# A change to a kernel

A Trainium2 kernel in Tile. Each change is traced through the code before it is run; then its result is given, and at the end why.

## The inputs

From the reference program:

~~~python
D_MODEL = 1024
BATCH = 1
SEQ = 1024
DEPTH = 1
MIX_WIDTH = D_MODEL
N_MIXERS = 4
GROUP_WIDTH = MIX_WIDTH // N_MIXERS
ATT_HEADS = 4
ATT_VDIM = GROUP_WIDTH // ATT_HEADS
ATT_QK = ATT_VDIM // 2
Q_BLOCK = 128
CONV_WIDTH = 31
CONV_GROUPS = 4
FNET_GROUPS = 4
SGU_CHUNK = 128
SGU_GROUPS = 4
D_FF = 4 * D_MODEL
EPS = 1e-6
A_COLS = 3 * GROUP_WIDTH
B_COLS = 2 * GROUP_WIDTH
C_COLS = GROUP_WIDTH
D_COLS = 2 * GROUP_WIDTH
IN_COLS = A_COLS + B_COLS + C_COLS + D_COLS
kernel_name = "hybrid_parallel_mixer_encoder"
_first_inputs = setup_inputs
_narrow_inputs = setup_inputs
~~~

The reference program's inputs, by name, type and shape:

~~~text
x: float32 [1, 1024, 1024]
norm1_g: float32 [1, 1024]
w_in: float32 [1, 1024, 2048]
lam_q1: float32 [1, 32]
lam_k1: float32 [1, 32]
lam_q2: float32 [1, 32]
lam_k2: float32 [1, 32]
subln_g: float32 [1, 64]
conv_dw_w: float32 [1, 31, 256]
conv_dw_b: float32 [1, 256]
conv_ln_g: float32 [1, 256]
conv_ln_b: float32 [1, 256]
conv_pw_w: float32 [1, 256, 256]
conv_pw_b: float32 [1, 256]
fnet_w: float32 [1, 4, 64, 64]
fnet_b: float32 [1, 256]
sgu_ln_g: float32 [1, 256]
sgu_ln_b: float32 [1, 256]
sgu_w: float32 [1, 4, 128, 128]
sgu_b: float32 [1, 4, 128]
w_out: float32 [1, 1024, 1024]
norm2_g: float32 [1, 1024]
w_up: float32 [1, 1024, 4096]
w_down: float32 [1, 4096, 1024]
final_g: float32 [1024]
~~~

## The kernel

This version passes the check below.

~~~python
import math
from contextlib import ExitStack
import numpy as np
import concourse.bass as bass
import concourse.tile as tile
from concourse import mybir
from concourse.masks import make_identity
F32 = mybir.dt.float32
F32R = mybir.dt.float32r
BF16 = mybir.dt.bfloat16
AF = mybir.ActivationFunctionType
ALU = mybir.AluOpType
AX = mybir.AxisListType
PSUM = bass.MemoryType.PSUM
DRAM = bass.MemoryType.DRAM
P = 128
S = 1024
D = 1024
NB = 8
HEADS = 4
TAPS = 31
PAD = 15
DFF = 4096
EPS = 1e-6
SCALE = 32 ** -0.5
LAM_INIT = 0.8 - 0.6 * math.exp(-0.3 * 0)
HALF = math.sqrt(0.5)
NVEC = 77
class Trunk:
    def __init__(self, ctx, tc, io):
        self.tc, self.nc, self.io = tc, tc.nc, io
        self.sb = ctx.enter_context(tc.tile_pool(name="sb", bufs=1))
        self.ps = ctx.enter_context(tc.tile_pool(name="ps", bufs=1, space=PSUM))
        self.dr = ctx.enter_context(tc.tile_pool(name="dr", bufs=1, space=DRAM))
        self.n = 0
        self.turn = 0
        self.wturn = 0
        self.shared = False
        self.ticks = 0
        self.side = {}
        self.fillers = []
    def t(self, tag, shape, dt=F32, bufs=1):
        self.n += 1
        return self.sb.tile(shape, dt, tag=tag, name=f"{tag}_{self.n}", bufs=bufs)
    def big(self):
        self.n += 1
        return self.ps.tile([P, 1024], F32, tag="big", name=f"big_{self.n}", bufs=2)
    def sm(self, tag="tr"):
        self.n += 1
        return self.ps.tile([P, 512], F32, tag=tag, name=f"{tag}_{self.n}", bufs=2 if tag == "tr" else 1)
    def bank(self, tags):
        self.turn += 1
        return self.sm(tags[self.turn % len(tags)])
    def small(self, w, bufs=8):
        return self.t(f"c{w}", [P, w], F32, bufs=bufs)
    def at(self, tick, *fns):
        self.side.setdefault(tick, []).extend(fns)
    def tick(self):
        for f in self.side.pop(self.ticks, []):
            f()
        self.ticks += 1
    def fill(self, n=1):
        for _ in range(n):
            if self.fillers:
                self.fillers.pop(0)()
    def mm(self, *a, **k):
        self.tc.keep_in_program_order(self.nc.tensor.matmul(*a, **k))
    def tr(self, out, in_):
        self.tc.keep_in_program_order(self.nc.tensor.transpose(out, in_, self.ident))
    def split(self, src, hi, lo, eng=None):
        self.nc.scalar.copy(hi, src)
        (eng or self.nc.vector).tensor_tensor(lo, src, hi.bitcast(F32), op=ALU.subtract)
    def mm3(self, out, lh, ll, rh, rl, start, stop):
        self.mm(out, lh, rh, start=start, stop=False)
        self.mm(out, lh, rl, start=False, stop=False)
        self.mm(out, ll, rh, start=False, stop=stop)
    def power(self, out, in_, w):
        self.nc.gpsimd.tensor_tensor(out, in_, self.mhalf[:, :w], op=ALU.pow)
    def rstd_of(self, ss, n, w=1):
        v = self.small(w)
        self.nc.vector.tensor_scalar(v, ss, 1.0 / n, EPS, op0=ALU.mult, op1=ALU.add)
        r = self.small(w)
        self.power(r, v, w)
        return r
    def biased(self, src, b, hi, lo):
        self.nc.scalar.activation(hi, src, AF.Identity, bias=b)
        self.nc.vector.scalar_tensor_tensor(lo, src, b, hi.bitcast(F32), op0=ALU.add, op1=ALU.subtract)
    def wslots(self):
        if not self.shared:
            self.wturn ^= 1
        return [f"W{4 * self.wturn + x}" for x in range(4)]
    def weights(self, dram, j):
        slots = self.wslots()
        w = []
        for h in range(2):
            hi = self.t(slots[h], [P, 4, 256], F32R)
            lo = self.t(slots[2 + h], [P, 4, 256], F32R)
            st = self.t("stg", [P, 4, 256], F32, bufs=3)
            self.nc.sync.dma_start(st, dram[j, :, 4 * h:4 * h + 4, :])
            self.split(st, hi, lo, self.nc.gpsimd)
            w += [(hi[:, k, :], lo[:, k, :]) for k in range(4)]
        return w
    def constants(self):
        nc, io = self.nc, self.io
        self.ident = self.t("ident", [P, P])
        make_identity(nc, self.ident)
        self.mhalf = self.t("mhalf", [P, 32])
        nc.vector.memset(self.mhalf, -0.5)
        self.vec = self.t("vec", [P, NVEC])
        nc.sync.dma_start(self.vec, io["vec"])
        self.identb = self.t("identb", [P, P], BF16)
        nc.vector.tensor_copy(self.identb, self.ident)
        self.fold = self.t("fold", [P, 64])
        nc.vector.tensor_copy(self.fold[0:64], self.ident[0:64, 0:64])
        nc.vector.tensor_copy(self.fold[64:128], self.ident[64:128, 64:128])
        self.diag = self.t("diag", [P, HEADS, P], BF16)
        nc.gpsimd.dma_start(self.diag, io["diag"])
        v = self.vec
        self.dw_w = [v[:, 0:31], v[:, 31:62]]
        self.dw_b = [v[:, 62 + i:63 + i] for i in range(2)]
        self.ln_g = [v[:, 64 + i:65 + i] for i in range(2)]
        self.ln_b = [v[:, 66 + i:67 + i] for i in range(2)]
        self.pw_b = [v[:, 68 + i:69 + i] for i in range(2)]
        self.fn_b = [v[:, 70 + i:71 + i] for i in range(2)]
        self.subln = v[:, 72:73]
        self.sgu_b = [v[:, 73 + i:74 + i] for i in range(4)]
        self.qst = self.dr.tile([8, 112, S], F32, name="qst", tag="qst")
        self.kst = self.dr.tile([8, 112, S], F32, name="kst", tag="kst")
        self.vst = self.dr.tile([HEADS, P, NB, P], F32, name="vst", tag="vst")
    def bias_rows(self):
        for m in range(8):
            self.nc.sync.dma_start(self.qst[m, 96:112, :], self.io["qbias"][m // 2])
            self.nc.sync.dma_start(self.kst[m, 96:112, :], self.io["kbias"])
    def lam(self):
        nc, io = self.nc, self.io
        lv = self.t("lamv", [P, 4, 32])
        nc.sync.dma_start(lv, io["lamv"].partition_broadcast(P))
        nc.vector.tensor_tensor(lv[:, 0:2, :], lv[:, 0:2, :], lv[:, 2:4, :], op=ALU.mult)
        d = self.small(2)
        nc.vector.tensor_reduce(d, lv[:, 0:2, :], axis=AX.X, op=ALU.add)
        e = self.small(2)
        nc.scalar.activation(e, d, AF.Exp)
        self.neglam = self.t("neglam", [P, 1])
        nc.vector.tensor_scalar(self.neglam, e[:, 1:2], -LAM_INIT, None, op0=ALU.add)
        nc.vector.tensor_tensor(self.neglam, self.neglam, e[:, 0:1], op=ALU.subtract)
    def norm(self, xt, xn, gain):
        nc = self.nc
        ss = self.small(1)
        nc.scalar.activation(xn, xt, AF.Square, accum_out=ss)
        r = self.rstd_of(ss, D)
        nc.vector.scalar_tensor_tensor(xn, xt, r, gain, op0=ALU.mult, op1=ALU.mult)
    def transpose_in(self, xn, tb, ks, banks):
        ts = slice(tb * P, (tb + len(xn)) * P)
        for k in ks:
            pt = self.bank(banks)
            for i, x in enumerate(xn):
                self.tr(pt[:, i * P:(i + 1) * P], x[:, k * P:(k + 1) * P])
            self.split(pt[:, :len(xn) * P], self.xh[k][:, ts], self.xl[k][:, ts])
    def columns(self):
        w = self.ahead
        if self.groups:
            self.ahead = self.weights(self.io["w_in"], self.groups.pop(0))
        return w
    def cols_transposed(self, w, j):
        out = self.big()
        cs = slice(j * P, j * P + P)
        for h in range(2):
            ts = slice(512 * h, 512 * h + 512)
            for k in range(8):
                self.mm3(out[:, ts], w[k][0][:, cs], w[k][1][:, cs], self.xh[k][:, ts], self.xl[k][:, ts], k == 0, k == 7)
                if k % 4 == 3:
                    self.tick()
        return out
    def cols_tokens(self, w, tb):
        out = self.sm()[:, 0:256]
        ts = slice(tb * P, tb * P + P)
        for k in range(8):
            self.mm3(out, self.xh[k][:, ts], self.xl[k][:, ts], w[k][0], w[k][1], k == 0, k == 7)
        return out
    def phase_x(self):
        nc, io = self.nc, self.io
        self.xh = [self.t(f"X{k}", [P, S], F32R) for k in range(8)]
        self.xl = [self.t(f"X{8 + k}", [P, S], F32R) for k in range(8)]
        gain = self.t("gain", [P, D])
        nc.sync.dma_start(gain, io["norm1_g"].partition_broadcast(P))
        xt = [self.t(f"T{tb}", [P, D]) for tb in range(NB)]
        xn = [self.t(f"T{8 + tb}", [P, D]) for tb in range(NB)]
        for tb in range(NB):
            nc.sync.dma_start(xt[tb], io["x"][tb * P:(tb + 1) * P, :])
        banks = ("av", "fl")
        for g in (0, 2, 4, 6):
            for tb in range(g, g + 2):
                self.norm(xt[tb], xn[tb], gain)
            self.transpose_in(xn[g:g + 2], g, range(8), banks)
            if g == 2:
                self.mixer_d_start()
            if g >= 2:
                for tb in (g - 2, g - 1):
                    self.mixer_d_v(tb)
        for tb in (6, 7):
            self.mixer_d_v(tb)
    def mixer_d_start(self):
        nc, io = self.nc, self.io
        self.sgugb = self.t("stg", [P, 2, 256], F32, bufs=3)
        nc.sync.dma_start(self.sgugb, io["sgu_gb"].partition_broadcast(P))
        self.dw = self.columns()
        self.dv = [self.t(f"T{17 + h}", [P, 4, 256]) for h in range(2)]
        self.vh = [self.t(("T19", "T20")[h], [P, 4, 256], F32R) for h in range(2)]
        self.vl = [self.t(f"T{16 - 16 * h}", [P, 4, 256], F32R) for h in range(2)]
    def mixer_d_v(self, tb):
        nc, gb = self.nc, self.sgugb
        pt = self.cols_tokens(self.dw, tb)
        self.tick()
        vt = self.dv[tb // 4][:, tb % 4, :]
        nc.scalar.copy(vt, pt)
        st6 = self.small(6)
        nc.vector.bn_stats(st6, vt)
        mv = self.small(2)
        nc.vector.bn_aggr(mv, st6)
        var = self.small(1)
        nc.vector.tensor_scalar(var, mv[:, 1:2], EPS, None, op0=ALU.add)
        r = self.small(1)
        self.power(r, var, 1)
        nc.vector.tensor_scalar(vt, vt, mv[:, 0:1], r, op0=ALU.subtract, op1=ALU.mult)
        nc.gpsimd.tensor_tensor(vt, vt, gb[:, 0, :], op=ALU.mult)
        nc.gpsimd.tensor_tensor(vt, vt, gb[:, 1, :], op=ALU.add)
        self.split(vt, self.vh[tb // 4][:, tb % 4, :], self.vl[tb // 4][:, tb % 4, :])
    def mixer_d_u(self):
        w = self.columns()
        self.u = [self.t(f"T{7 + h}", [P, 4, 256]) for h in range(2)]
        for tb in range(NB):
            pt = self.cols_tokens(w, tb)
            self.nc.scalar.copy(self.u[tb // 4][:, tb % 4, :], pt)
            self.tick()
    def mixer_d_load(self):
        nc, io = self.nc, self.io
        self.sguw = self.t("T15", [P, 2, 4, P], F32R)
        st = self.t("stg", [P, 4, P], F32, bufs=3)
        nc.sync.dma_start(st, io["sgu_wT"])
        self.split(st, self.sguw[:, 0], self.sguw[:, 1])
    def mixer_d_gate(self, g):
        nc = self.nc
        pt = self.bank(("av", "fl"))
        ps = pt.rearrange("p (n c) -> p n c", n=8)
        gs = slice(64 * g, 64 * g + 64)
        for h in range(2):
            self.mm3(ps[:, 4 * h:4 * h + 4, :], self.sguw[:, 0, g, :], self.sguw[:, 1, g, :],
                     self.vh[h][:, :, gs], self.vl[h][:, :, gs], True, True)
        for h in range(2):
            ug = self.u[h][:, :, gs]
            nc.vector.scalar_tensor_tensor(ug, ps[:, 4 * h:4 * h + 4, :], self.sgu_b[g], ug, op0=ALU.add, op1=ALU.mult)
    def mixer_d_out(self, c, h):
        if c == h == 0:
            tags = ["T17", "T18", "T5", "T6"]
            self.yd = [[self.t(tags[2 * i + x], [P, S], F32R) for x in range(2)] for i in range(2)]
        pt = self.bank(("av", "fl"))
        for i in range(4):
            self.tr(pt[:, i * P:(i + 1) * P], self.u[h][:, i, c * P:(c + 1) * P])
        ts = slice(512 * h, 512 * h + 512)
        self.split(pt, self.yd[c][0][:, ts], self.yd[c][1][:, ts])
    def mixer_b_cols(self):
        nc = self.nc
        w = self.columns()
        sig = [self.t(f"T{13 + c}", [P, S]) for c in range(2)]
        for c in range(2):
            g = self.cols_transposed(w, c)
            nc.scalar.activation(sig[c], g, AF.Sigmoid)
        w = self.columns()
        self.z, self.acc = [], []
        for c in range(2):
            z = self.t(f"T{1 + c}", [P, S + 2 * PAD])
            nc.gpsimd.memset(z[:, 0:PAD], 0.0)
            nc.gpsimd.memset(z[:, PAD + S:], 0.0)
            a = self.cols_transposed(w, c)
            nc.vector.tensor_tensor(z[:, PAD:PAD + S], a, sig[c], op=ALU.mult)
            self.z.append(z)
    def conv_tap(self, c, j):
        nc, z = self.nc, self.z[c]
        if j == 0:
            self.acc.append(self.t(f"T{3 + c}", [P, S]))
            nc.vector.tensor_scalar(self.acc[c], z[:, 0:S], self.dw_w[c][:, 0:1], self.dw_b[c], op0=ALU.mult, op1=ALU.add)
        else:
            nc.vector.scalar_tensor_tensor(self.acc[c], z[:, j:j + S], self.dw_w[c][:, j:j + 1], self.acc[c],
                                           op0=ALU.mult, op1=ALU.add)
    def mixer_b_load(self):
        nc, io = self.nc, self.io
        self.pw = self.t("T1", [P, 2, 2, 256], F32R)
        st = self.t("stg", [P, 2, 256], F32, bufs=3)
        nc.sync.dma_start(st, io["conv_pw_w"])
        self.split(st, self.pw[:, 0], self.pw[:, 1])
    def mixer_b_norm(self, q):
        nc = self.nc
        if q == 0:
            self.xc = [self.t(("T0", "T16")[h], [P, 4, 256]) for h in range(2)]
            self.sq = self.t("T2", [P, 2, 2, 256])
        pt = self.sm("av")
        for i in range(2):
            for c in range(2):
                tb = 2 * q + i
                self.tr(pt[:, (2 * i + c) * P:(2 * i + c + 1) * P], self.acc[c][:, tb * P:(tb + 1) * P])
        pv = pt.rearrange("p (n c) -> p n c", c=64)
        mu = self.small(8)
        nc.vector.tensor_reduce(mu, pv, axis=AX.X, op=ALU.add)
        nc.vector.tensor_scalar(mu, mu, 1.0 / 64, None, op0=ALU.mult)
        x = self.xc[q // 2][:, 2 * (q % 2):2 * (q % 2) + 2, :].rearrange("p i (g c) -> p (i g) c", c=64)
        nc.vector.tensor_tensor(x, pv, mu.unsqueeze(2).broadcast_to([P, 8, 64]), op=ALU.subtract)
        s2 = self.sq[:, q % 2].rearrange("p i (g c) -> p (i g) c", c=64)
        nc.scalar.activation(s2, x, AF.Square)
        var = self.small(8)
        nc.vector.tensor_reduce(var, s2, axis=AX.X, op=ALU.add)
        rs = self.rstd_of(var, 64, 8)
        nc.vector.tensor_tensor(x, x, rs.unsqueeze(2).broadcast_to([P, 8, 64]), op=ALU.mult)
    def mixer_b_silu(self, c, h):
        nc = self.nc
        if c == h == 0:
            self.zh = [self.t(f"T{12 + i}", [P, S], F32R) for i in range(2)]
            self.zl = [self.t(f"T{3 + i}", [P, S], F32R) for i in range(2)]
        pt = self.bank(("av", "fl"))
        for i in range(4):
            self.tr(pt[:, i * P:(i + 1) * P], self.xc[h][:, i, c * P:(c + 1) * P])
        z2 = self.sq.rearrange("p a b c -> p (a b c)")[:, 512 * (c % 2):512 * (c % 2) + 512]
        nc.scalar.activation(z2, pt, AF.Silu, bias=self.ln_b[c], scale=self.ln_g[c])
        ts = slice(512 * h, 512 * h + 512)
        self.split(z2, self.zh[c][:, ts], self.zl[c][:, ts])
    def mixer_b_out(self, c, h):
        if c == h == 0:
            tags = ["T7", "T8", "T9", "T10"]
            self.yb = [[self.t(tags[2 * i + x], [P, S], F32R) for x in range(2)] for i in range(2)]
        pt = self.sm("fl")
        ts = slice(512 * h, 512 * h + 512)
        cs = slice(c * P, c * P + P)
        for k in range(2):
            self.mm3(pt, self.pw[:, 0, k, cs], self.pw[:, 1, k, cs], self.zh[k][:, ts], self.zl[k][:, ts], k == 0, k == 1)
        self.biased(pt, self.pw_b[c], self.yb[c][0][:, ts], self.yb[c][1][:, ts])
    def qk_cols(self, which):
        nc = self.nc
        w = self.columns()
        dst = (self.qst, self.kst)[which]
        for j in range(2):
            ps = self.cols_transposed(w, j)
            hi = self.t("stg", [P, S], F32R, bufs=3)
            lo = self.t("stg", [P, S], F32R, bufs=3)
            if which == 0:
                nc.scalar.activation(hi, ps, AF.Copy, scale=SCALE)
                nc.vector.scalar_tensor_tensor(lo, ps, SCALE, hi.bitcast(F32), op0=ALU.mult, op1=ALU.subtract)
                rows = (hi, hi, lo)
            else:
                self.split(ps, hi, lo)
                rows = (hi, lo, hi)
            for m in range(4):
                for r in range(3):
                    nc.sync.dma_start(dst[4 * j + m, 32 * r:32 * r + 32, :], rows[r][32 * m:32 * m + 32, :].bitcast(F32))
    def v_cols(self):
        nc = self.nc
        w = self.columns()
        for tb in range(NB):
            pt = self.cols_tokens(w, tb)
            vv = self.t("avs", [P, HEADS, P], F32R, bufs=2)
            src = pt.rearrange("p (h c) -> p h c", h=HEADS)
            self.split(src, vv[:, :, 0:64], vv[:, :, 64:128])
            nc.sync.dma_start(self.vst[:, :, tb, :].rearrange("h p x -> p h x"), vv.bitcast(F32))
            self.tick()
    def mixer_c_cols(self):
        w = self.columns()
        tags = ["T9", "T10", "T11", "T12"]
        self.ct = [[self.t(tags[2 * c + x], [P, S], F32R) for x in range(2)] for c in range(2)]
        for c in range(2):
            ps = self.cols_transposed(w, c)
            self.split(ps, self.ct[c][0], self.ct[c][1])
    def mixer_c_load(self):
        nc, io = self.nc, self.io
        self.fc = self.t("T14", [P, 2, P], F32R)
        nc.gpsimd.dma_start(self.fc, io["dft_ch"])
        self.nyq = self.t("nyq", [P, 2], F32R)
        nc.gpsimd.dma_start(self.nyq, io["nyq"])
    def mixer_c_channels(self, q):
        if q == 0:
            self.x1 = [self.t(("T13", "T0")[h], [P, 4, 256]) for h in range(2)]
        pt = self.sm("fl")
        for i in range(2):
            ts = slice((2 * q + i) * P, (2 * q + i + 1) * P)
            for c in range(2):
                self.mm3(pt[:, 256 * i + c * P:256 * i + (c + 1) * P], self.ct[c][0][:, ts], self.ct[c][1][:, ts],
                         self.fc[:, 0, :], self.fc[:, 1, :], True, True)
        self.nc.scalar.copy(self.x1[q // 2][:, 2 * (q % 2):2 * (q % 2) + 2, :], pt.rearrange("p (i c) -> p i c", i=2))
    def mixer_c_eight(self):
        nc, io = self.nc, self.io
        tt, stt = nc.vector.tensor_tensor, nc.vector.scalar_tensor_tensor
        x1 = self.x1
        sa = self.t("T9", [P, 4, 256])
        da = self.t("T10", [P, 4, 256])
        tt(sa, x1[0], x1[1], op=ALU.add)
        tt(da, x1[0], x1[1], op=ALU.subtract)
        em = self.t("T14", [P, 4, 256])
        c0 = self.t("T7", [P, 4, 256])
        c1 = self.t("T8", [P, 4, 256])
        tt(em[:, 0:2, :], sa[:, 0:2, :], sa[:, 2:4, :], op=ALU.add)
        tt(c0[:, 2:4, :], sa[:, 0:2, :], sa[:, 2:4, :], op=ALU.subtract)
        tt(c0[:, 0, :], em[:, 0, :], em[:, 1, :], op=ALU.add)
        tt(c0[:, 1, :], em[:, 0, :], em[:, 1, :], op=ALU.subtract)
        self.csh = [self.t(x, [P, 4, 256], F32R) for x in ("T11", "T12")]
        self.csl = [self.t(x, [P, 4, 256], F32R) for x in ("T13", "T0")]
        self.split(c0, self.csh[0], self.csl[0])
        tt(em[:, 2, :], da[:, 1, :], da[:, 3, :], op=ALU.subtract)
        tt(em[:, 3, :], da[:, 1, :], da[:, 3, :], op=ALU.add)
        stt(c1[:, 0, :], em[:, 2, :], HALF, da[:, 0, :], op0=ALU.mult, op1=ALU.add)
        stt(c1[:, 1, :], em[:, 2, :], -HALF, da[:, 0, :], op0=ALU.mult, op1=ALU.add)
        stt(c1[:, 2, :], em[:, 3, :], HALF, da[:, 2, :], op0=ALU.mult, op1=ALU.add)
        stt(c1[:, 3, :], em[:, 3, :], HALF, da[:, 2, :], op0=ALU.mult, op1=ALU.subtract)
        self.split(c1, self.csh[1], self.csl[1])
        self.tabs = []
        for i, tag in enumerate(("T15", "T16", "T19", "T20")):
            tb = self.t(tag, [P, 2, 8, 64], F32R)
            nc.gpsimd.dma_start(tb, io["dft_pos"][i])
            self.tabs.append(tb)
        fw = self.fw = self.t("T14", [P, 2, 2, 256], F32R)
        self.fwn = self.t("gain", [P, 2, 256], F32R)
        raw = self.t("stg", [P, 4, 256], F32, bufs=3)
        nc.sync.dma_start(raw[0:66], io["fnet_w4"])
        tt(raw[0:66, 0, :], raw[0:66, 0, :], raw[0:66, 1, :], op=ALU.add)
        tt(raw[0:62, 2, :], raw[0:62, 3, :], raw[0:62, 2, :], op=ALU.subtract)
        self.split(raw[0:66, 0, :], fw[0:66, 0, 0, :], fw[0:66, 0, 1, :])
        self.split(raw[0:62, 2, :], fw[0:62, 1, 0, :], fw[0:62, 1, 1, :])
        for x in range(2):
            nc.vector.tensor_scalar(self.fwn[0:62, x, :], fw[0:62, 1, x, :].bitcast(F32), -1.0, None, op0=ALU.mult)
        self.ah = self.t("T7", [66, 2, 514], F32R)
        self.al = self.t("T8", [66, 2, 514], F32R)
        self.bh = self.t("T9", [62, 2, 514], F32R)
        self.bl = self.t("T10", [62, 2, 514], F32R)
        for b in (self.bh, self.bl):
            nc.vector.memset(b.bitcast(F32)[:, :, 512:514], 0.0)
    def mixer_c_positions(self, pr, which):
        cosr = {0: (0, 0), 4: (0, 1), 2: (0, 2), 1: (1, 0), 3: (1, 1)}
        sinr = {2: (0, 3), 1: (1, 2), 3: (1, 3)}
        n0, n = ((0, 66), (66, 62))[which]
        cs = slice(pr * P + n0, pr * P + n0 + n)
        pv = self.sm("fl").rearrange("p (r k) -> p r k", r=8)[0:n]
        tc, ts = self.tabs[2 * which], self.tabs[2 * which + 1]
        def stat(ref):
            i, j = ref
            return self.csh[i][:, j, cs], self.csl[i][:, j, cs]
        for r in (0, 4):
            self.mm3(pv[:, r, :], *stat(cosr[r]), tc[:, 0, r, :], tc[:, 1, r, :], True, True)
        for r in (2, 1, 3):
            rr = slice(r, 9 - r, 8 - 2 * r)
            self.mm3(pv[:, rr, :], *stat(cosr[r]), tc[:, 0, rr, :], tc[:, 1, rr, :], True, False)
            self.mm3(pv[:, rr, :], *stat(sinr[r]), ts[:, 0, rr, :], ts[:, 1, rr, :], False, True)
        hi, lo = ((self.ah, self.al), (self.bh, self.bl))[which]
        self.split(pv.rearrange("p r k -> p k r"), hi[:, pr, 0:512].rearrange("p (k r) -> p k r", r=8),
                   lo[:, pr, 0:512].rearrange("p (k r) -> p k r", r=8))
        if which == 0:
            pn = self.sm("av")[0:n, 0:2]
            lh, ll = stat(cosr[0])
            self.mm(pn, lh, self.nyq, start=True, stop=False)
            self.mm(pn, ll, self.nyq, start=False, stop=True)
            self.split(pn, hi[:, pr, 512:514], lo[:, pr, 512:514])
    def mixer_c_out(self, pr, half):
        if pr == half == 0:
            tags = ["T15", "T11", "T19", "T20"]
            self.yc = [[self.t(tags[2 * c + x], [P, S], F32R) for x in range(2)] for c in range(2)]
        fw = self.fw
        ws = slice(pr * P, pr * P + P)
        ks = slice(half, half + 512)
        pt = self.sm("fl")
        self.mm3(pt, fw[0:66, 0, 0, ws], fw[0:66, 0, 1, ws], self.ah[:, pr, ks], self.al[:, pr, ks], True, False)
        m = fw[:, 1] if half == 0 else self.fwn
        self.mm3(pt, m[0:62, 0, ws], m[0:62, 1, ws], self.bh[:, pr, ks], self.bl[:, pr, ks], False, True)
        os = slice(0, 512) if half == 0 else slice(1023, 511, -1)
        self.biased(pt, self.fn_b[pr], self.yc[pr][0][:, os], self.yc[pr][1][:, os])
    def load_k(self, h, tags):
        self.ks = []
        for m in range(2):
            kt = self.t(tags[m], [112, S], F32R, bufs=3 if tags[m] == "stg" else 1)
            self.nc.sync.dma_start(kt.bitcast(F32), self.kst[2 * h + m])
            self.ks.append(kt)
    def load_v(self, h):
        v = self.t(f"X{4 + h % 2}", [P, NB, P], F32R)
        self.nc.sync.dma_start(v.bitcast(F32), self.vst[h])
        self.vs[h] = v
    def load_q(self, h, half, tag):
        self.qt = self.t(tag, [112, 2, 512], F32R, bufs=3 if tag == "stg" else 1)
        self.nc.sync.dma_start(self.qt.bitcast(F32), self.qst[2 * h:2 * h + 2, :, 512 * half:512 * half + 512].rearrange("m r t -> r m t"))
    def scores(self, n, step):
        nc = self.nc
        h, pr = divmod(n, 4)
        i, m = divmod(step, 2)
        if step == 0:
            if n == 0:
                self.load_k(0, ("stg", "stg"))
                self.load_q(0, 0, "stg")
            else:
                if n == 1 or pr == 0:
                    self.load_k(h, (f"X{2 * (h % 2)}", f"X{2 * (h % 2) + 1}"))
                if n == 1 or pr % 2 == 0:
                    self.load_q(h, pr // 2, ("X6", "X7")[pr // 2])
                if pr == 0:
                    self.load_v(h)
            self.st[n] = dict(h=h, pr=pr, sums=[None, None], rec=[None, None], w=[[None, None], [None, None]])
        st = self.st[n]
        qb = 2 * pr + i
        if m == 0:
            st["sums"][i] = self.small(2)
        sc = self.big()
        q = self.qt[:, m, (qb % 4) * P:(qb % 4 + 1) * P]
        for kh in range(2):
            own = qb - 4 * kh
            if not 0 <= own < 4:
                parts = [(0, 4)]
            else:
                parts = [x for x in ((0, own), (own, own + 1), (own + 1, 4)) if x[0] < x[1]]
            for x, y in parts:
                cs = slice(512 * kh + P * x, 512 * kh + P * y)
                dg = x == own and y == own + 1
                self.mm(sc[:, cs], q, self.ks[m][:, cs], start=True, stop=not dg)
                if dg:
                    self.mm(sc[:, cs], self.identb, self.diag[:, h, :], start=False, stop=True)
        nm = self.small(1)
        nc.vector.tensor_reduce(nm, sc, axis=AX.X, op=ALU.max, negate=True)
        if m == 0:
            tag = self.p1.pop(0)
            self.p1.append(tag)
        else:
            tag = f"W{4 + qb % 4}"
        p = self.t(tag, [P, S])
        nc.scalar.activation(p, sc, AF.Exp, bias=nm, accum_out=st["sums"][i][:, m:m + 1])
        st["w"][i][m] = p
        if m == 1:
            self.combine(n, i)
    def combine(self, n, i):
        nc = self.nc
        st = self.st[n]
        sums = st["sums"][i]
        rec = st["rec"][i] = self.small(2)
        nc.vector.reciprocal(rec, sums)
        cc = self.small(1)
        nc.vector.scalar_tensor_tensor(cc, sums[:, 0:1], self.neglam, rec[:, 1:2], op0=ALU.mult, op1=ALU.mult)
        p1, p2 = st["w"][i]
        if i == 1:
            nc.vector.scalar_tensor_tensor(p1, p2, cc, p1, op0=ALU.mult, op1=ALU.add)
        else:
            nc.gpsimd.tensor_scalar(p2, p2, cc, 0.0, op0=ALU.mult, op1=ALU.add)
            nc.gpsimd.tensor_tensor(p1, p1, p2, op=ALU.add)
    def turned(self, n, kp):
        st = self.st[n]
        pv = self.sm().rearrange("p (k q) -> p k q", k=2)
        for i in range(2):
            for kk in range(2):
                kb = 2 * kp + kk
                self.tr(pv[:, kk, i * P:(i + 1) * P], st["w"][i][0][:, kb * P:(kb + 1) * P])
        wt = self.t(("X12", "X13")[kp % 2], [P, 2, 2, 256], F32R)
        self.split(pv, wt[:, 0], wt[:, 1])
        st["wt"] = st.get("wt", []) + [wt]
    def apply(self, n, kp):
        st = self.st[n]
        if kp == 0:
            st["av"] = self.sm("av")
        av, v, wt = st["av"], self.vs[st["h"]], st["wt"][kp]
        for kk in range(2):
            kb = 2 * kp + kk
            if kb > 0:
                self.mm(av[0:64, 0:256], v[:, kb, 0:64], wt[:, 1, kk, :], start=False, stop=False)
            self.mm(av[:, 0:256], v[:, kb, :], wt[:, 0, kk, :], start=kb == 0, stop=kb == 7)
            if kb == 0:
                self.mm(av[0:64, 0:256], v[:, kb, 0:64], wt[:, 1, kk, :], start=False, stop=False)
        if kp == 3:
            st["avs"] = self.t("avs", [P, 256], F32, bufs=2)
            self.nc.scalar.copy(st["avs"], av[:, 0:256])
    def heads_out(self, n):
        nc = self.nc
        st = self.st.pop(n)
        h, pr = st["h"], st["pr"]
        po = self.sm("fl")
        for i in range(2):
            self.mm(po[:, 64 * i:64 * i + 64], st["avs"][:, i * P:(i + 1) * P], self.fold, start=True, stop=True)
        ss = self.small(2)
        oo = self.t("oo", [P, P], F32, bufs=2)
        nc.scalar.copy(oo, po[:, 0:P])
        junk = self.t("junk", [P, P], F32)
        for i in range(2):
            nc.scalar.activation(junk[:, 64 * i:64 * i + 64], oo[:, 64 * i:64 * i + 64], AF.Square,
                                 scale=st["rec"][i][:, 0:1], accum_out=ss[:, i:i + 1])
        r = self.rstd_of(ss, 64, 2)
        for i in range(2):
            qb = 2 * pr + i
            nc.vector.tensor_scalar(self.ya[qb // 4][:, qb % 4, 64 * h:64 * h + 64], oo[:, 64 * i:64 * i + 64],
                                    st["rec"][i][:, 0:1], r[:, i:i + 1], op0=ALU.mult, op1=ALU.mult)
        if h == HEADS - 1:
            self.fillers += self.w_out_a(pr)
    def attention(self):
        N = 4 * HEADS
        for n in range(N):
            more = n + 1 < N
            for kp in range(4):
                self.turned(n, kp)
                if kp > 0:
                    self.apply(n, kp - 1)
                if more:
                    self.scores(n + 1, kp)
                if kp == 2 and n > 0:
                    self.heads_out(n - 1)
                self.fill(2 if n >= 12 else 1)
            self.apply(n, 3)
            self.fill()
            if n == 0:
                self.fillers += self.w_out_bcd()
        self.heads_out(N - 1)
    def attended(self, pr):
        nc, ya = self.nc, self.ya
        pv = self.sm("fl").rearrange("p (c q) -> p c q", c=2)
        for c in range(2):
            for i in range(2):
                qb = 2 * pr + i
                self.tr(pv[:, c, i * P:(i + 1) * P], ya[qb // 4][:, qb % 4, c * P:(c + 1) * P])
        yt = self.yt = self.t("stg", [P, 2, 2, 256], F32R, bufs=3)
        nc.scalar.activation(yt[:, 0], pv, AF.Copy, scale=self.subln_s)
        nc.vector.scalar_tensor_tensor(yt[:, 1], pv, self.subln_s, yt[:, 0].bitcast(F32), op0=ALU.mult, op1=ALU.subtract)
    def w_out_bcd(self):
        nc, io = self.nc, self.io
        tags = ["T0", "T1", "T2", "T3", "T4", "T12", "T13", "T16"]
        self.x2 = [None] * NB
        ys = self.yb + self.yc + self.yd
        box = {}
        def half(j, tb, part):
            ts = slice(tb * P, tb * P + P)
            if part == 0:
                if j == 0:
                    self.x2[tb] = self.t(tags[tb], [P, D])
                    nc.sync.dma_start(self.x2[tb], io["x"][tb * P:(tb + 1) * P, :])
                if tb == 0:
                    box["w"] = self.weights(io["w_out"], j)
                box["pt"] = self.sm("fl")
            pt, w = box["pt"], box["w"]
            for k in range(3 * part, 3 * part + 3):
                self.mm3(pt[:, :256], ys[k][0][:, ts], ys[k][1][:, ts], w[2 + k][0], w[2 + k][1], k == 0, k == 5)
            if part == 1:
                xs = self.x2[tb][:, 256 * j:256 * j + 256]
                nc.vector.tensor_tensor(xs, pt[:, :256], xs, op=ALU.add)
        def whole(j, tb):
            half(j, tb, 0)
            half(j, tb, 1)
        return [lambda j=j, tb=tb: whole(j, tb) for j in range(4) for tb in range(NB)] + [self.w_out_a_weights]
    def w_out_a_weights(self):
        nc, io = self.nc, self.io
        slots = self.wslots()
        self.wa = []
        for k in range(2):
            hi = self.t(slots[k], [P, D], F32R)
            lo = self.t(slots[2 + k], [P, D], F32R)
            st = self.t("stg", [P, D], F32, bufs=3)
            nc.sync.dma_start(st.rearrange("p (j c) -> p j c", j=4), io["w_out"][:, :, k, :].rearrange("j p c -> p j c"))
            self.split(st, hi, lo, nc.gpsimd)
            self.wa.append((hi, lo))
        self.p1.remove("gain")
        self.gain = self.t("gain", [P, D])
        nc.sync.dma_start(self.gain, io["norm2_g"].partition_broadcast(P))
    def w_out_a(self, pr):
        nc = self.nc
        xn = []
        def rows(i):
            yt, wa = self.yt, self.wa
            tb = 2 * pr + i
            ts = slice(i * P, i * P + P)
            for j in range(2):
                pt = self.sm("fl")
                cs = slice(512 * j, 512 * j + 512)
                for k in range(2):
                    self.mm3(pt, yt[:, 0, k, ts], yt[:, 1, k, ts], wa[k][0][:, cs], wa[k][1][:, cs], k == 0, k == 1)
                nc.vector.tensor_tensor(self.x2[tb][:, cs], pt, self.x2[tb][:, cs], op=ALU.add)
            xn.append(self.t("stg", [P, D], F32, bufs=3))
            self.norm(self.x2[tb], xn[i], self.gain)
        def turn(ks):
            if pr == 0 and ks[0] == 0:
                tags = ["T5", "T6", "T7", "T8", "T9", "T10", "T11", "X6", "T15", "T17", "T18", "T19", "T20", "X0", "X1", "X4"]
                self.xh = [self.t(tags[k], [P, S], F32R) for k in range(8)]
                self.xl = [self.t(tags[8 + k], [P, S], F32R) for k in range(8)]
            self.transpose_in(xn, 2 * pr, ks, ("fl", "fl") if pr < 3 else ("tr", "fl", "tr", "av"))
        return [lambda: self.attended(pr), lambda: rows(0), lambda: rows(1)] + [
            lambda k=k: turn(range(2 * k, 2 * k + 2)) for k in range(4)]
    def up_weights(self, f):
        i = f % 2
        wu = [self.t(f"W{4 + 2 * i + x}", [P, 8, P], F32R) for x in range(2)]
        st = self.t("stg", [P, 8, P], F32, bufs=3)
        self.nc.sync.dma_start(st, self.io["w_up"][f])
        self.split(st, wu[0], wu[1])
        self.wu[f] = wu
    def down_weights(self, f):
        i = f % 2
        wd = [self.t(f"W{2 * i + x}", [P, D], F32R) for x in range(2)]
        st = self.t("stg", [P, D], F32, bufs=3)
        self.nc.sync.dma_start(st, self.io["w_down"][f])
        self.split(st, wd[0], wd[1])
        self.wd[f] = wd
    def up(self, f, h):
        nc = self.nc
        if h == 0:
            self.ups[f] = self.big()
        up, wu = self.ups[f], self.wu[f]
        ts = slice(512 * h, 512 * h + 512)
        for k in range(8):
            self.mm3(up[:, ts], wu[0][:, k, :], wu[1][:, k, :], self.xh[k][:, ts], self.xl[k][:, ts], k == 0, k == 7)
        if h == 1:
            r = self.t(("X13", "X14")[f % 2], [P, S])
            nc.scalar.activation(r, up, AF.Relu)
            nc.vector.tensor_tensor(r, r, r, op=ALU.mult)
            gh = self.t(f"X{7 + f % 3}", [P, S], F32R)
            gl = self.t(f"X{10 + f % 3}", [P, S], F32R)
            self.split(r, gh, gl)
            self.gs[f] = gh, gl
    def down(self, f, tb):
        ts = slice(tb * P, tb * P + P)
        for j in range(2):
            cs = slice(512 * j, 512 * j + 512)
            pt = self.bank(("tr", "av", "tr", "fl"))
            for i in range(2):
                g, d = self.gs[f + i], self.wd[f + i]
                self.mm3(pt, g[0][:, ts], g[1][:, ts], d[0][:, cs], d[1][:, cs], i == 0, i == 1)
            self.nc.vector.tensor_tensor(self.x2[tb][:, cs], pt, self.x2[tb][:, cs], op=ALU.add)
    def mlp(self):
        self.wu, self.wd, self.ups, self.gs = {}, {}, {}, {}
        self.fill(len(self.fillers) - 7)
        for f in range(2):
            self.up_weights(f)
        last = DFF // P - 2
        self.fill()
        self.up(0, 0)
        self.fill(2)
        self.up(1, 0)
        self.fill(4)
        self.up(0, 1)
        self.up(1, 1)
        for f in range(0, last + 2, 2):
            for i in range(2):
                self.down_weights(f + i)
                if f < last:
                    self.up_weights(f + 2 + i)
            if f < last:
                self.up(f + 2, 0)
            for tb in range(NB):
                self.down(f, tb)
                if f == last:
                    self.final(tb)
            if f < last:
                self.up(f + 2, 1)
                self.up(f + 3, 0)
                self.up(f + 3, 1)
    def final(self, tb):
        nc, io = self.nc, self.io
        if tb == 0:
            self.gain = self.t("gain", [P, D])
            nc.sync.dma_start(self.gain, io["final_g"].partition_broadcast(P))
        o = self.t(("X2", "X3")[tb % 2], [P, D])
        self.norm(self.x2[tb], o, self.gain)
        nc.sync.dma_start(io["out"][tb * P:(tb + 1) * P, :], o)
    def run(self):
        self.constants()
        self.groups = [7, 4, 3, 6, 5, 0, 1, 2]
        self.ahead = self.weights(self.io["w_in"], self.groups.pop(0))
        for c in range(2):
            for j in range(TAPS):
                self.at(20 + 16 * c + j // 2, lambda c=c, j=j: self.conv_tap(c, j))
        self.at(28, self.mixer_d_load, self.mixer_c_load, self.bias_rows, self.lam)
        for g in range(4):
            self.at(33 + g, lambda g=g: self.mixer_d_gate(g))
        for x in range(4):
            self.at(37 + x, lambda x=x: self.mixer_d_out(x // 2, x % 2))
        for q in range(4):
            self.at(41 + q, lambda q=q: self.mixer_c_channels(q))
        self.at(44, self.mixer_c_eight)
        for x in range(4):
            self.at(50 + 2 * x, lambda x=x: self.mixer_c_positions(x // 2, x % 2))
        self.at(55, self.mixer_b_load)
        for x in range(4):
            self.at(58 + x, lambda x=x: self.mixer_c_out(x // 2, x % 2))
        for q in range(4):
            self.at(57 + q, lambda q=q: self.mixer_b_norm(q))
        for x in range(2):
            self.at(62 + x, lambda x=x: self.scores(0, x))
        self.phase_x()
        self.mixer_b_cols()
        self.mixer_d_u()
        self.mixer_c_cols()
        self.qk_cols(0)
        self.qk_cols(1)
        self.st, self.vs = {}, {}
        self.p1 = ["T14", "gain", "X8", "X9", "X10", "X11"]
        self.subln_s = self.t("sublns", [P, 1])
        self.nc.vector.tensor_scalar(self.subln_s, self.subln, 1.0 - LAM_INIT, None, op0=ALU.mult)
        self.v_cols()
        assert not self.side
        self.shared, self.wturn = True, 0
        self.load_v(0)
        self.ya = [self.t(("X14", "X15")[i], [P, 4, 256]) for i in range(2)]
        for x in range(4):
            if x > 1:
                self.scores(0, x)
            self.mixer_b_silu(x // 2, x % 2)
        self.fillers += [lambda x=x: self.mixer_b_out(x // 2, x % 2) for x in range(4)]
        self.attention()
        self.shared = False
        self.mlp()
def _f32r(a):
    b = np.ascontiguousarray(a, np.float32).view(np.uint32).astype(np.uint64)
    b = (b + 0x7FF + ((b >> 12) & 1)) & 0xFFFFF000
    return b.astype(np.uint32).view(np.float32)
def _pair(a):
    hi = _f32r(a.astype(np.float32))
    lo = _f32r((a - hi.astype(np.float64)).astype(np.float32))
    return hi, lo
def _constants():
    c = {}
    ch = np.arange(64)[:, None]
    cos = np.cos(2 * np.pi * ch * np.arange(33) / 64)
    sin = np.sin(2 * np.pi * ch * np.arange(1, 32) / 64)
    m = np.zeros((128, 128))
    for g in range(2):
        m[64 * g:64 * g + 64, 33 * g:33 * g + 33] = cos
        m[64 * g:64 * g + 64, 66 + 31 * g:97 + 31 * g] = sin
    c["dft_ch"] = np.stack(_pair(m), 1)
    b = np.arange(128)[:, None, None]
    r = np.arange(8)[None, :, None]
    k = 8 * np.arange(64)[None, None, :] + r
    ang = 2 * np.pi * ((b * k) % 1024) / 1024
    sg = np.where(r > 4, 1.0, -1.0)
    tabs = [np.cos(ang), sg * np.sin(ang), np.sin(ang), -sg * np.cos(ang)]
    c["dft_pos"] = np.stack([np.stack(_pair(t / 256), 1) for t in tabs])
    c["nyq"] = np.repeat(((-1.0) ** np.arange(128) / 256)[:, None], 2, 1).astype(np.float32)
    slopes = [2.0 ** (-8.0 * (i + 1) / HEADS) for i in range(HEADS)]
    pos = np.arange(S)
    ind = (pos[None, :] // P == np.arange(NB)[:, None]).astype(np.float64)
    sign = np.sign(pos[None, :] // P - np.arange(NB)[:, None])
    c["kbias"] = np.concatenate([ind, ind * pos], 0).astype(np.float32)
    c["qbias"] = np.stack([np.concatenate([-s * sign * pos, s * sign], 0) for s in slopes]).astype(np.float32)
    d = np.abs(np.arange(P)[:, None] - np.arange(P)[None, :])
    c["diag"] = np.stack([-s * d for s in slopes], 1).astype(np.float32)
    return c
def _layouts(a):
    o = {}
    f = lambda n: np.asarray(a[n])
    o["x"] = f("x")[0]
    for n in ("norm1_g", "norm2_g"):
        o[n] = f(n)[0]
    o["final_g"] = f("final_g")
    for n in ("w_in", "w_out"):
        w = f(n)[0]
        o[n] = w.reshape(8, P, w.shape[1] // 256, 256).transpose(2, 1, 0, 3)
    o["w_up"] = f("w_up")[0].reshape(8, P, DFF // P, P).transpose(2, 1, 0, 3)
    o["w_down"] = f("w_down")[0].reshape(DFF // P, P, D)
    o["lamv"] = np.stack([f(n)[0] for n in ("lam_q1", "lam_q2", "lam_k1", "lam_k2")])
    o["sgu_gb"] = np.stack([f("sgu_ln_g")[0], f("sgu_ln_b")[0]])
    o["sgu_wT"] = f("sgu_w")[0].transpose(2, 0, 1)
    o["conv_pw_w"] = f("conv_pw_w")[0].reshape(2, P, 256).transpose(1, 0, 2)
    two = lambda n: f(n)[0].reshape(2, P).T
    dw = f("conv_dw_w")[0].reshape(TAPS, 2, P).transpose(2, 1, 0).reshape(P, 2 * TAPS)
    sub = np.tile(f("subln_g")[0], 2)[:, None]
    o["vec"] = np.concatenate([dw, two("conv_dw_b"), two("conv_ln_g"), two("conv_ln_b"), two("conv_pw_b"),
                               two("fnet_b"), sub, f("sgu_b")[0].T], 1)
    w = f("fnet_w")[0]
    w4 = np.zeros((66, 4, 2, 128), w.dtype)
    for pr in range(2):
        for g in range(2):
            e = slice(64 * g, 64 * g + 64)
            wg = w[2 * pr + g]
            w4[33 * g:33 * g + 33, 0, pr, e] = wg[0:33]
            w4[33 * g + 1:33 * g + 32, 1, pr, e] = wg[63:32:-1]
            w4[31 * g:31 * g + 31, 2, pr, e] = wg[1:32]
            w4[31 * g:31 * g + 31, 3, pr, e] = wg[63:32:-1]
    o["fnet_w4"] = w4.reshape(66, 4, 256)
    return {n: np.ascontiguousarray(v) for n, v in o.items()}
def kernel(**inputs):
    import concourse.bacc as bacc
    from concourse.bass_utils import run_bass_kernel_spmd
    nc = bacc.Bacc("TRN2", target_bir_lowering=False, num_devices=1)
    arrays, io = {}, {}
    for name, a in {**_layouts(inputs), **_constants()}.items():
        a = np.ascontiguousarray(a)
        arrays[f"in_{name}_dram"] = a
        io[name] = nc.dram_tensor(f"in_{name}_dram", a.shape, mybir.dt.from_np(a.dtype), kind="ExternalInput").ap()
    io["out"] = nc.dram_tensor("out_0_dram", (S, D), F32, kind="ExternalOutput").ap()
    with tile.TileContext(nc, schedule_with_timeline_sim=True) as tc, ExitStack() as ctx:
        Trunk(ctx, tc, io).run()
    r = run_bass_kernel_spmd(nc, [arrays], core_ids=[0])
    return r.results[0]["out_0_dram"].reshape(1, S, D)
~~~

## The check

Each version is built for the chip and then run in the instruction-level simulator with its race detector on. The run must end, and the outputs must be finite and agree with the reference within bounds. A version can fail by a data race, a semaphore race, a deadlock, NaN or inf, wrong values, a read of memory that it has not written, or a refusal by the build. The simulator fills memory that was never written with NaN and refuses most reads of bytes that still belong to an earlier tile. Tile gives a tile its slot at its first write; tiles of one tag take their slots in the order in which the code first writes them, while other ready work may be reordered; a deadlock over slots is found when the kernel is built.

## Change 1, to the kernel above

~~~diff
--- before.py
+++ after.py
@@ -150,12 +150,18 @@
         r = self.rstd_of(ss, D)
         nc.vector.scalar_tensor_tensor(xn, xt, r, gain, op0=ALU.mult, op1=ALU.mult)
     def transpose_in(self, xn, tb, ks, banks):
-        ts = slice(tb * P, (tb + len(xn)) * P)
-        for k in ks:
-            pt = self.bank(banks)
+        w = len(xn) * P
+        ts = slice(tb * P, tb * P + w)
+        if banks == "big":
+            pt = self.big()
+            places = [pt[:, i * w:(i + 1) * w] for i in range(len(ks))]
+        else:
+            places = [self.bank(banks)[:, :w] for _ in ks]
+        for k, pt in zip(ks, places):
             for i, x in enumerate(xn):
                 self.tr(pt[:, i * P:(i + 1) * P], x[:, k * P:(k + 1) * P])
-            self.split(pt[:, :len(xn) * P], self.xh[k][:, ts], self.xl[k][:, ts])
+        for k, pt in zip(ks, places):
+            self.split(pt, self.xh[k][:, ts], self.xl[k][:, ts])
     def columns(self):
         w = self.ahead
         if self.groups:
@@ -181,17 +187,19 @@
         nc, io = self.nc, self.io
         self.xh = [self.t(f"X{k}", [P, S], F32R) for k in range(8)]
         self.xl = [self.t(f"X{8 + k}", [P, S], F32R) for k in range(8)]
-        gain = self.t("gain", [P, D])
-        nc.sync.dma_start(gain, io["norm1_g"].partition_broadcast(P))
         xt = [self.t(f"T{tb}", [P, D]) for tb in range(NB)]
         xn = [self.t(f"T{8 + tb}", [P, D]) for tb in range(NB)]
+        gain = self.t("gain", [P, D])
         for tb in range(NB):
             nc.sync.dma_start(xt[tb], io["x"][tb * P:(tb + 1) * P, :])
-        banks = ("av", "fl")
+            if tb == 1:
+                nc.sync.dma_start(gain, io["norm1_g"].partition_broadcast(P))
+                self.ahead = self.weights(io["w_in"], self.groups.pop(0))
         for g in (0, 2, 4, 6):
             for tb in range(g, g + 2):
                 self.norm(xt[tb], xn[tb], gain)
-            self.transpose_in(xn[g:g + 2], g, range(8), banks)
+            for q in range(2):
+                self.transpose_in(xn[g:g + 2], g, range(4 * q, 4 * q + 4), "big")
             if g == 2:
                 self.mixer_d_start()
             if g >= 2:
@@ -567,8 +575,7 @@
             self.nc.scalar.copy(st["avs"], av[:, 0:256])
     def heads_out(self, n):
         nc = self.nc
-        st = self.st.pop(n)
-        h, pr = st["h"], st["pr"]
+        st = self.st[n]
         po = self.sm("fl")
         for i in range(2):
             self.mm(po[:, 64 * i:64 * i + 64], st["avs"][:, i * P:(i + 1) * P], self.fold, start=True, stop=True)
@@ -579,31 +586,41 @@
         for i in range(2):
             nc.scalar.activation(junk[:, 64 * i:64 * i + 64], oo[:, 64 * i:64 * i + 64], AF.Square,
                                  scale=st["rec"][i][:, 0:1], accum_out=ss[:, i:i + 1])
-        r = self.rstd_of(ss, 64, 2)
+        st["oo"], st["r"] = oo, self.rstd_of(ss, 64, 2)
+    def heads_scaled(self, n):
+        st = self.st.pop(n)
+        h, pr = st["h"], st["pr"]
         for i in range(2):
             qb = 2 * pr + i
-            nc.vector.tensor_scalar(self.ya[qb // 4][:, qb % 4, 64 * h:64 * h + 64], oo[:, 64 * i:64 * i + 64],
-                                    st["rec"][i][:, 0:1], r[:, i:i + 1], op0=ALU.mult, op1=ALU.mult)
-        if h == HEADS - 1:
-            self.fillers += self.w_out_a(pr)
+            self.nc.vector.tensor_scalar(self.ya[qb // 4][:, qb % 4, 64 * h:64 * h + 64], st["oo"][:, 64 * i:64 * i + 64],
+                                         st["rec"][i][:, 0:1], st["r"][:, i:i + 1], op0=ALU.mult, op1=ALU.mult)
     def attention(self):
         N = 4 * HEADS
+        ahead = 6
+        a = {pr: self.w_out_a(pr) for pr in range(4)}
         for n in range(N):
-            more = n + 1 < N
             for kp in range(4):
                 self.turned(n, kp)
                 if kp > 0:
                     self.apply(n, kp - 1)
-                if more:
-                    self.scores(n + 1, kp)
-                if kp == 2 and n > 0:
-                    self.heads_out(n - 1)
-                self.fill(2 if n >= 12 else 1)
+                m, step = divmod(4 * n + kp + ahead, 4)
+                if m < N:
+                    self.scores(m, step)
+                if n > 0:
+                    if kp == 1:
+                        self.heads_out(n - 1)
+                    if kp == 3:
+                        self.heads_scaled(n - 1)
+                if n < 14 or kp % 2 == 0:
+                    self.fill()
             self.apply(n, 3)
-            self.fill()
+            if n < 14:
+                self.fill()
             if n == 0:
                 self.fillers += self.w_out_bcd()
-        self.heads_out(N - 1)
+            if n >= 13:
+                self.fillers += a[n - 13]
+        self.tail = a[3]
     def attended(self, pr):
         nc, ya = self.nc, self.ya
         pv = self.sm("fl").rearrange("p (c q) -> p c q", c=2)
@@ -678,7 +695,8 @@
             lambda k=k: turn(range(2 * k, 2 * k + 2)) for k in range(4)]
     def up_weights(self, f):
         i = f % 2
-        wu = [self.t(f"W{4 + 2 * i + x}", [P, 8, P], F32R) for x in range(2)]
+        tags = ("X2", "X3") if f == 2 else (f"W{4 + 2 * i}", f"W{5 + 2 * i}")
+        wu = [self.t(tag, [P, 8, P], F32R) for tag in tags]
         st = self.t("stg", [P, 8, P], F32, bufs=3)
         self.nc.sync.dma_start(st, self.io["w_up"][f])
         self.split(st, wu[0], wu[1])
@@ -693,14 +711,22 @@
     def up(self, f, h):
         nc = self.nc
         if h == 0:
-            self.ups[f] = self.big()
+            if f == 2:
+                self.ups[f] = [self.sm(), self.sm()]
+            else:
+                up = self.big()
+                self.ups[f] = [up[:, 0:512], up[:, 512:1024], up]
         up, wu = self.ups[f], self.wu[f]
         ts = slice(512 * h, 512 * h + 512)
         for k in range(8):
-            self.mm3(up[:, ts], wu[0][:, k, :], wu[1][:, k, :], self.xh[k][:, ts], self.xl[k][:, ts], k == 0, k == 7)
+            self.mm3(up[h], wu[0][:, k, :], wu[1][:, k, :], self.xh[k][:, ts], self.xl[k][:, ts], k == 0, k == 7)
         if h == 1:
             r = self.t(("X13", "X14")[f % 2], [P, S])
-            nc.scalar.activation(r, up, AF.Relu)
+            if f == 2:
+                for i in range(2):
+                    nc.scalar.activation(r[:, 512 * i:512 * i + 512], up[i], AF.Relu)
+            else:
+                nc.scalar.activation(r, up[2], AF.Relu)
             nc.vector.tensor_tensor(r, r, r, op=ALU.mult)
             gh = self.t(f"X{7 + f % 3}", [P, S], F32R)
             gl = self.t(f"X{10 + f % 3}", [P, S], F32R)
@@ -717,30 +743,37 @@
             self.nc.vector.tensor_tensor(self.x2[tb][:, cs], pt, self.x2[tb][:, cs], op=ALU.add)
     def mlp(self):
         self.wu, self.wd, self.ups, self.gs = {}, {}, {}, {}
-        self.fill(len(self.fillers) - 7)
-        for f in range(2):
+        last = DFF // P - 2
+        for f in range(3):
             self.up_weights(f)
-        last = DFF // P - 2
-        self.fill()
+        self.heads_out(15)
+        self.fill(len(self.fillers))
         self.up(0, 0)
+        self.heads_scaled(15)
+        self.fillers += self.tail
+        self.fill(1)
+        self.up(1, 0)
         self.fill(2)
-        self.up(1, 0)
+        self.up(2, 0)
         self.fill(4)
         self.up(0, 1)
         self.up(1, 1)
         for f in range(0, last + 2, 2):
             for i in range(2):
                 self.down_weights(f + i)
-                if f < last:
+                if f < last and f + i > 0:
                     self.up_weights(f + 2 + i)
-            if f < last:
+            if f == 0:
+                self.up(2, 1)
+            elif f < last:
                 self.up(f + 2, 0)
             for tb in range(NB):
                 self.down(f, tb)
                 if f == last:
                     self.final(tb)
             if f < last:
-                self.up(f + 2, 1)
+                if f > 0:
+                    self.up(f + 2, 1)
                 self.up(f + 3, 0)
                 self.up(f + 3, 1)
     def final(self, tb):
@@ -754,7 +787,6 @@
     def run(self):
         self.constants()
         self.groups = [7, 4, 3, 6, 5, 0, 1, 2]
-        self.ahead = self.weights(self.io["w_in"], self.groups.pop(0))
         for c in range(2):
             for j in range(TAPS):
                 self.at(20 + 16 * c + j // 2, lambda c=c, j=j: self.conv_tap(c, j))
@@ -791,8 +823,7 @@
         self.load_v(0)
         self.ya = [self.t(("X14", "X15")[i], [P, 4, 256]) for i in range(2)]
         for x in range(4):
-            if x > 1:
-                self.scores(0, x)
+            self.scores(*divmod(2 + x, 4))
             self.mixer_b_silu(x // 2, x % 2)
         self.fillers += [lambda x=x: self.mixer_b_out(x // 2, x % 2) for x in range(4)]
         self.attention()
~~~

### Trace

1. Hunks in order.
- `transpose_in`: either four 256-column places in one `big()` tile, or one `bank` tile per k. All transposes come first, then all splits.
- `phase_x`: `gain` and the first `weights` are issued after `xt[1]`; transposes go to `"big"`.
- `heads_out` is split in two; `heads_scaled` does the write to `ya` and the pop.
- `attention`: scores run 6 steps ahead, `w_out_a` lists are built early, and the fill rate changes.
- `up_weights`: f=2 uses tags X2/X3. `up`: f=2 uses two `tr` banks.
- `mlp`: new order, with `up(2,*)` early and three weight loads first.
- `run`: the first `weights` is removed, and four scores are interleaved with silu.

2. `transpose_in` with "big". Each call has 4 ks, w = 256, so the places cover 0..1023, two per 2 KiB bank. Could the split of k0 read bank 0 while PE writes k1 there? The splits follow all transposes in code, and Tile serializes same-bank accesses of two engines within a tensor. The same rule keeps the DVE read of k0 from meeting the ACT read of k1. The Trainium skill's page on PSUM says colliding reads are an error too, so this ordering matters, and it is Tile's to make. Nothing accumulates, so cleared written-bits do no harm. PSUM stays at 2×2 + 2 + 1 + 1 = 8 banks.

3. `transpose_in` from `turn` with `("fl", "fl")`. `fl` has one slot, and both tiles are taken before either split. The transposes of k0 fill tile A. The transposes of k1 need A's slot, whose release needs `self.split(pt, ...)` of k0, written later in the code. Is that a cycle? The split reads only A and writes `xh[k]`/`xl[k]`, whose slots (T5, T15, X6, X0, ...) were last read by earlier PE work. It is ready work on ACT and DVE, and only the matmuls and transposes are kept in program order. It can therefore go first and free A; nothing loops. For pr=3 the tags alternate `tr` with `fl` or `av`, so a pair never needs two `tr`.

4. `phase_x`. `self.groups` is set before `phase_x`, and `self.ahead` is set at tb=1, before `mixer_d_start` calls `columns()`. It is still the first `weights` call, so the W4/W0 alternation is unchanged. `gain` is loaded before the first `norm`. The 32 `bank` calls dropped leave `turn` unchanged mod 4, and tick numbering does not move.

5. Step sequence of scores. Ticks 62 and 63 give steps 0, 1; `divmod(2 + x, 4)` gives (0,2), (0,3), (1,0), (1,1). Attention at n=0, kp=0 gives divmod(6,4) = (1,2). The last, 63, falls at 4n+kp = 57, n=14, kp=1. No gap or repeat, so `self.ks` and `self.qt` always match the step.

6. p1 tags with the longer lead. At n, kp=2, `scores(n+2, 0)` makes live p1 tiles: 2 of n, 2 of n+1, 1 of n+2 = 5. Six tags at first, five once `p1.remove("gain")` runs. When is that? 4 `mixer_b_out` go in n=0; 33 fillers then go at 5 per n: 30 in n=1..6, the 33rd at n=7, kp=2, after `scores(9,0)`. Tile index 18 took T14; gain's last use was index 13 = (6,1), already turned. The list is X8, X9, X10, X11, T14. Index 19 = (9,1), at n=8, kp=0, takes X8 from (7,0), last read in `turned(7,3)`. Index 20 takes X9 from (7,1), also finished. Every reuse follows the last read.

7. Tag `c2`, 8 slots. `rec` now lives from `combine` to `heads_scaled`. In iteration N at kp=1, `rec` of N-1, N and N+1 make 6; `ss` and `v` make 8; `r` enters once `ss` is read. At kp=2: 6 + r + `sums(N+2,0)` = 8. At kp=3 `rec(N+2,0)` is a ninth and must wait, while `heads_scaled(N-1)`, which frees three, comes later in the code. Does it deadlock?

8. `heads_scaled(N-1)` reads `oo`, `rec` and `r`, all written at or before kp=1 (`r` by gpsimd) with no newer `c2` tile. It is ready DVE work and may pass the blocked `reciprocal`. No PE work it needs lies behind that reciprocal. After it, live falls to rec 2+2+1 plus sums, so the next first write fits. A stall of scheduling, then, not a cycle.

9. V, K and Q slots. `load_v(2)` (X4) is issued at 4n+kp = 26, n=6; `v` of head 0 was last read in `apply(3,3)`. K of head 2 reuses X0/X1 after scores of n≤3, earlier on PE. `scores(1,0)` before silu takes X0, X1, X6, X8, whose last readers are in `v_cols`, already traced.

10. `heads_scaled` placement. `st["oo"]` has two buffers and lives kp=1 to kp=3. `self.st[n]` is popped only there. `a[n-13]` joins after n: a[0] after `heads_scaled(12)` at n=13, a[1] after 13, a[2] after 14. The lists are only closures; `self.x2`, `self.gain`, `self.yt` are read when called, after `w_out_a_weights` at n=7.

11. Entry of `mlp`. n=14 and n=15 fill twice each: attended, rows0, rows1, turn0 of a[0]. `stg` then holds xn0 and xn1, one slot free. The three `up_weights` staging tiles pass through it one at a time: their splits write W4..W7, freed by `combine`, and X2/X3, K of head 3 whose last read is `scores(15,3)`. `fill(len)` then finishes a[0..2], 17 closures.

12. Data for `up`. `up(0,0)`, `up(1,0)`, `up(2,0)` read tokens 0:512, pairs 0 and 1, done. `heads_scaled(15)` precedes `tail`; fill 1, 2, 4 runs its seven before `up(0,1)` reads 512:1024.

13. `tr` in `up(2,*)`. `up(2,0)` holds one of two `tr` slots; the pr=3 turns cycle the other; `up(2,1)` takes it before any `down`. Both Relu reads then free them.

14. Loop. `up_weights(2)` is skipped at f=0, i=0; `up_weights(3)` takes W6/W7 after `up(1,1)`. gs[2] is X9/X12, distinct from X7/X10 and X8/X11, so running `up(2,1)` before the downs overwrites nothing. For f=2 and later the order is as before. `final` reuses X2/X3 long after wu[2]. For f≠2 `up[0]`, `up[1]` and `up[2]` are the halves and the whole.

15. Weighing. No wrong value, missing producer or new space appears. The riskiest new accesses are the ninth `c2` tile and the paired `fl` tiles; each is closed because the freeing instruction (`heads_scaled`, the k0 split) depends on nothing blocked. The residual risk is a slot deadlock at build. The forecast is a pass.

Verdict before the run: it passes the check (chance of passing: 85 in 100).

### Result

The version passed the check.

## Why change 1 passed

A near version deadlocked:

~~~text
DeadlockException: Deadlock detected!
Tile big_1070_5402 (needed by I-5403, InstMatmult from kernel.py::67) is waiting for a slot of tag 'big' of pool 'ps' (bufs=2); all of that tag's slots are held by big_1054_5294, big_1057_5329.
Tile stg_1119_5764 (needed by I-5765, InstDMACopy from kernel.py::708) is waiting for a slot of tag 'stg' of pool 'sb' (bufs=3); all of that tag's slots are held by stg_1060_5370, stg_1066_5394, stg_1093_5543.
Tile W6_1091_5541 (needed by I-5545, InstTensorCopy from kernel.py::71) is waiting for a slot of tag 'W6' of pool 'sb' (bufs=1); all of that tag's slots are held by W6_992_5047.
[cut]
~~~

From that version to this one:

~~~diff
--- before.py
+++ after.py
@@ -712,12 +712,20 @@
         nc = self.nc
         if h == 0:
-            self.ups[f] = self.big()
+            if f == 2:
+                self.ups[f] = [self.sm(), self.sm()]
+            else:
+                up = self.big()
+                self.ups[f] = [up[:, 0:512], up[:, 512:1024], up]
         up, wu = self.ups[f], self.wu[f]
         ts = slice(512 * h, 512 * h + 512)
         for k in range(8):
-            self.mm3(up[:, ts], wu[0][:, k, :], wu[1][:, k, :], self.xh[k][:, ts], self.xl[k][:, ts], k == 0, k == 7)
+            self.mm3(up[h], wu[0][:, k, :], wu[1][:, k, :], self.xh[k][:, ts], self.xl[k][:, ts], k == 0, k == 7)
         if h == 1:
             r = self.t(("X13", "X14")[f % 2], [P, S])
-            nc.scalar.activation(r, up, AF.Relu)
+            if f == 2:
+                for i in range(2):
+                    nc.scalar.activation(r[:, 512 * i:512 * i + 512], up[i], AF.Relu)
+            else:
+                nc.scalar.activation(r, up[2], AF.Relu)
             nc.vector.tensor_tensor(r, r, r, op=ALU.mult)
             gh = self.t(f"X{7 + f % 3}", [P, S], F32R)
~~~

The tight place is `mlp`, which now opens three `up` groups before any is closed. `up(0, 0)` and `up(1, 0)` each write a `big` tile, and `big` has `bufs=2`. Those tiles are released only by the Relu in `up(0, 1)` and `up(1, 1)`, which the code writes after `up(2, 0)`.

The near version took a third `big` tile for f=2. Its first matmul had to wait for a Relu, while the matmuls feeding that Relu stand behind it, because `mm` passes every matmul through `keep_in_program_order`. The message shows the slot wait, and the order comes from the code: `big_1070_5402`, needed by an `InstMatmult`, waits, and the holders are `big_1054_5294` and `big_1057_5329`. The `stg` and `W6` lines are likely consequences.

The line that prevents it is `self.ups[f] = [self.sm(), self.sm()]`. Only the first half is written in `up(2, 0)`, so one `tr` slot is held. The pr=3 turns draw pairs from `("tr", "fl", "tr", "av")`, never two `tr`, so the other slot suffices. `up(2, 1)` takes it before the first `down`, and the two Relu reads free both.

The deciding rule joins slot allocation at first write, shown in the message, with program order on PE, from the code. In the kernel before change 1 only f=0 and f=1 were open together.

On a chip. No chip run of this version is shown, and a pass in the simulator leaves that open.

The trace in hindsight. Step 13 decided it: one `tr` slot for `up(2,0)`, the other cycling, both freed by Relu. It never said that `up(0,0)` and `up(1,0)` already hold both `big` slots, which is why f=2 must use `tr`; step 15 ranked the ninth `c2` tile and the paired `fl` tiles as riskier.

Recounted: 17 closures left at `fill(len(self.fillers))`, the last score at 4n+kp = 57, and the 33rd filler at n=7, kp=2.

The pass settles that the build finds no cycle over the `c2` slots in step 7 or the `fl` pairs in step 3.

To carry over. When a change writes another PSUM tile before earlier ones are released, count the PSUM slots of its tag that are still held, and check whether the instruction that frees one depends on a matmul placed later in the fixed PE order.
